# A change to a kernel

A Trainium2 kernel in Tile. Each change is traced through the code before it is run; then its result is given, and at the end why.

## The inputs

From the reference program:

~~~python
D_MODEL = 2048
BATCH = 1
SEQ = 256
DEPTH = 1
DEC_BATCH = 8
DEC_SEQ = 4
PAST_LEN = 2048
PAGE_SIZE = 128
D_MIX = 2 * D_MODEL
D_SSD = D_MIX // 2
SSD_HEAD_DIM = 64
SSD_HEADS = D_SSD // SSD_HEAD_DIM
SSD_GROUPS = 4
SSD_STATE = 128
SSD_CHUNK = 128
CONV_W = 4
CONV_DIM = D_SSD + 2 * SSD_GROUPS * SSD_STATE
D_CM = D_MIX - D_SSD
CM_GROUPS = 16
CM_GROUP_DIM = D_CM // CM_GROUPS
CM_CHUNK = 128
D_FF = -(-(8 * D_MODEL) // (3 * 256)) * 256
D_PLE = 256
D_IN = 2 * D_SSD + 2 * SSD_GROUPS * SSD_STATE + SSD_HEADS + 2 * D_CM
EPS = 1e-6
kernel_name = "hybrid_ssd_chunkmlp_decoder_step"
_first_inputs = setup_inputs
~~~

The reference program's inputs, by name, type and shape:

~~~text
x_prompt: float32 [1, 256, 2048]
x_sample: float32 [8, 4, 2048]
state_ssm: float32 [1, 8, 32, 64, 128]
state_conv: float32 [1, 8, 3, 3072]
p_prompt: float32 [1, 1, 256, 256]
p_sample: float32 [1, 8, 4, 256]
g_mix: float32 [1, 2048]
w_in: float32 [1, 2048, 9248]
conv_w: float32 [1, 4, 3072]
conv_b: float32 [1, 3072]
dt_bias: float32 [1, 32]
a_log: float32 [1, 32]
d_skip: float32 [1, 32]
g_ssd: float32 [1, 2048]
g_cm: float32 [1, 2048]
w_s: float32 [1, 16, 128, 128]
b_s: float32 [1, 16, 128]
w_out: float32 [1, 4096, 2048]
g_ffn: float32 [1, 2048]
w_gate: float32 [1, 2048, 5632]
w_up: float32 [1, 2048, 5632]
w_down: float32 [1, 5632, 2048]
g_pg: float32 [1, 2048]
w_pg: float32 [1, 2048, 2048]
w_ple: float32 [1, 256, 2048]
g_final: float32 [2048]
~~~

## The kernel

This version passes the check below. Parts that the changes do not touch are left out, as marked.

~~~python
import math
from contextlib import ExitStack
import numpy as np
import concourse.bass as bass
import concourse.tile as tile
from concourse import mybir
from concourse._compat import with_exitstack
F32 = mybir.dt.float32
F32R = mybir.dt.float32r
I32 = mybir.dt.int32
AF = mybir.ActivationFunctionType
ALU = mybir.AluOpType
PSUM = bass.MemoryType.PSUM
P = 128
# ... lines 15 to 21 stand in the diff
NVEC = 232
C_T1, C_U, C_I, C_I4, C_RM, C_TS, C_US, C_BM = 0, 128, 256, 384, 416, 424, 552, 680
NCST = 936
@with_exitstack
def hybrid_step(ctx: ExitStack, tc: tile.TileContext, xT, wa, wd, wple, pT, vec, cst, wdt, dtal,
                sconv, h0T, wsT, wsS, bsP, bsS,
                o_y, o_ssmp, o_conv, o_ssms, o_v):
    nc = tc.nc
# ... lines 30 to 39 stand in the diff
        return cp.tile(shape, dt, tag=name, name=name, bufs=bufs)
    def r3(ap, b):
        return ap.rearrange("p (a b) -> p a b", b=b)
    def bc_in(ap, n):
        return ap.unsqueeze(2).to_broadcast([ap.shape[0], ap.shape[1], n])
    def bc_mid(ap, n):
        return ap.unsqueeze(1).to_broadcast([ap.shape[0], n, ap.shape[1]])
    def f32(ap):
        return ap.bitcast(F32)
    def rsqrt_compact(ss, n, eps, name):
        x = small([P, 3], name + "x")
        y = small([P, 3], name + "y")
        t = small([P, 3], name + "t")
        nc.vector.tensor_scalar(x, ss, 1.0 / n, eps, op0=ALU.mult, op1=ALU.add)
        nc.vector.tensor_scalar(t.bitcast(I32), x.bitcast(I32), 1, None, op0=ALU.logical_shift_right)
        nc.vector.tensor_scalar(y.bitcast(I32), t.bitcast(I32), -1, 0x5F3759DF, op0=ALU.mult, op1=ALU.add)
        for _ in range(3):
            nc.vector.tensor_mul(t, y, y)
            nc.vector.scalar_tensor_tensor(t, t, -0.5, x, op0=ALU.mult, op1=ALU.mult)
# ... lines 59 to 80 stand in the diff
    class SumSq:
# ... lines 82 to 95 stand in the diff
        elif const is not None:
            nc.scalar.activation(hi, x, AF.Copy, scale=const)
            nc.vector.scalar_tensor_tensor(lo, x, const, f32(hi), op0=ALU.mult, op1=ALU.subtract)
        else:
            nc.scalar.copy(hi, x)
            nc.vector.tensor_sub(lo, x, f32(hi))
        return hi, lo
    def load(src, k):
        raw = st.tile([P, 2048], F32, tag="raw", name="raw")
        nc.sync.dma_start(raw[:, :k * P], src.rearrange("p k m -> p (k m)"))
        return raw
    def split_w(raw, k0, n):
        w_hi = st.tile([P, 1024], F32R, tag="whi", name="whi")
        w_lo = st.tile([P, 1024], F32R, tag="wlo", name="wlo")
        a, b = w_hi[:, :n * P], w_lo[:, :n * P]
        r = raw[:, k0 * P:(k0 + n) * P]
        nc.scalar.copy(a, r)
        nc.vector.tensor_sub(b, r, f32(a))
        return w_hi, w_lo
    def mm3(ps, w, k, act, first, last):
        hi, lo = act
        wh, wl = w[0][:, k * P:(k + 1) * P], w[1][:, k * P:(k + 1) * P]
# ... lines 118 to 129 stand in the diff
                for i in range(n):
                    mm3(ps, w, i, acts[at], at == 0, at == total - 1)
                    at += 1
        return ps
    vecs = small([P, NVEC], "vec")
    csts = small([P, NCST], "cst")
    dtals = small([P, 64], "dtal")
    scv = small([P, 24, 8, 3], "scv")
    cvo = small([P, 24, 9, 3], "cvo")
    ones = small([P, P], "ones")
    T1, U, ident = (csts[:, c:c + P] for c in (C_T1, C_U, C_I))
    I4 = csts[:, C_I4:C_I4 + 32]
    rmask = csts[:, C_RM:C_RM + 8]
    TsR, UsR = csts[0:32, C_TS:C_TS + P], csts[0:32, C_US:C_US + P]
    Ts, Us = TsR[:, 0:32], UsR[:, 0:32]
# ... lines 145 to 196 stand in the diff
        nc.vector.reciprocal(w, w)
        nc.vector.tensor_mul(w, w, t)
        nc.vector.tensor_mul(s, w, w)
        nc.vector.tensor_scalar_mul(t, s, 1.0 / 17.0)
        for j in (15, 13, 11, 9, 7, 5, 3):
            nc.vector.scalar_tensor_tensor(t, t, 1.0 / j, s, op0=ALU.add, op1=ALU.mult)
        nc.vector.scalar_tensor_tensor(t, t, 1.0, w, op0=ALU.add, op1=ALU.mult)
        nc.vector.tensor_scalar_max(x, x, 0.0)
        nc.vector.scalar_tensor_tensor(dt, t, 2.0, x, op0=ALU.mult, op1=ALU.add)
# ... lines 206 to 211 stand in the diff
        nc.tensor.matmul(ps[:, 64:96], lhsT=UsR, rhs=dtA[0:32, 2], start=True, stop=True)
# ... lines 213 to 226 stand in the diff
        cb = st.tile([P, 315], F32, tag="cbuf", name="cbuf", bufs=2)
        pr, sa = cb[:, 0:259], cb[:, 259:315].rearrange("p (b t) -> p b t", t=7)
        nc.gpsimd.memset(pr[:, 0:3], 0.0)
        nc.gpsimd.tensor_copy(sa[:, :, 0:3], scv[:, i])
        nc.vector.tensor_mul(pr[:, 3:259], ps[:, 0:256], rs[:, 0:256])
        nc.vector.tensor_mul(sa[:, :, 3:7], r3(ps[:, 256:288], 4), r3(rs[:, 256:288], 4))
        nc.gpsimd.tensor_copy(cvo[:, i, 0], pr[:, 256:259])
        nc.gpsimd.tensor_copy(cvo[:, i, 1:9], sa[:, :, 4:7])
# ... lines 235 to 242 stand in the diff
            nc.vector.scalar_tensor_tensor(asm, sa[:, :, j:j + 4], wt[j], asm, op0=ALU.mult, op1=ALU.add)
        nc.scalar.activation(t, a, AF.Tanh)
        nc.vector.scalar_tensor_tensor(a, t, 1.0, a, op0=ALU.add, op1=ALU.mult)
        conv[i] = a
    def ssd_group(g):
        sd = sd_box["pool"]
# ... lines 249 to 382 stand in the diff
        nc.vector.tensor_mul(zr, ps, rs_box["rs"])
        nc.scalar.activation(t, zr, AF.Tanh, scale=0.5)
        nc.vector.scalar_tensor_tensor(zr, t, 1.0, zr, op0=ALU.add, op1=ALU.mult)
# ... lines 386 to 401 stand in the diff
        nc.scalar.activation(t, t, AF.Tanh, scale=GELU_B)
# ... lines 403 to 409 stand in the diff
        v, t = gelu2(ps)
        nv.add(v, scratch=t)
# ... lines 412 to 466 stand in the diff
    def advance(n=1):
        for _ in range(n):
            while side:
                try:
                    next(side[0])
# ... lines 472 to 522 stand in the diff
        ps = mtile([wa[88 + m]], ycat[16:])
# ... lines 524 to 529 stand in the diff
    for half in range(2):
        hid = []
# ... lines 532 to 586 stand in the diff
    c[:, C_T1:C_T1 + P] = i[:, None] <= i[None, :]
    c[:, C_U:C_U + P] = i[:, None] > i[None, :]
    c[:, C_I:C_I + P] = i[:, None] == i[None, :]
    tok = i % 32
    c[:, C_I4:C_I4 + 32] = tok[:, None] == np.arange(32)[None, :]
    c[:, C_RM:C_RM + 8] = (tok // 4)[:, None] == np.arange(8)[None, :]
    a = np.arange(32)
    same = (a[:, None] // 4) == (tok[None, :] // 4)
    c[0:32, C_TS:C_TS + P] = same & (a[:, None] <= tok[None, :])
    c[0:32, C_US:C_US + P] = same & (a[:, None] > tok[None, :])
    c[:, C_BM:C_BM + 256] = ((a[None, :] // 4) == np.arange(8)[:, None]).reshape(1, 256)
    return c
def _tiles(w):
    k, m = w.shape
    return w.reshape(k // P, P, m // P, P).transpose(2, 1, 0, 3)
def _cols(v):
    return v.reshape(-1, P).T
def _layout(a):
    f = {k: np.asarray(v) for k, v in a.items()}
    x = np.concatenate([f["x_prompt"].reshape(256, 2048), f["x_sample"].reshape(32, 2048)])
    p = np.concatenate([f["p_prompt"].reshape(256, 256), f["p_sample"].reshape(32, 256)])
    w_in = f["w_in"][0]
    wi = _tiles(np.concatenate([w_in[:, :5120], w_in[:, 5152:]], axis=1))
# ... lines 610 to 616 stand in the diff
    wple = _tiles(f["w_ple"][0]).reshape(2, 8, P, 2, P).transpose(0, 2, 1, 3, 4).reshape(2, P, 2048)
    cw = f["conv_w"][0].reshape(4, 24, P).transpose(2, 1, 0).reshape(P, 96)
    vec = np.concatenate([_cols(f["g_mix"][0]), _cols(f["g_ffn"][0]), _cols(f["g_pg"][0]), _cols(f["g_final"]),
                          _cols(f["g_ssd"][0]), _cols(f["g_cm"][0]), _cols(np.repeat(f["d_skip"][0], 64)),
                          _cols(f["conv_b"][0]), cw], axis=1)
    dtal = np.broadcast_to(np.concatenate([f["dt_bias"][0], f["a_log"][0]]), (P, 64))
    h0 = f["state_ssm"][0].transpose(3, 0, 1, 2).reshape(P, 2, 4, 4, 512).transpose(3, 1, 0, 2, 4)
    ws = f["w_s"][0]
    bs = f["b_s"][0]
    out = dict(
        xT=x.T.reshape(16, P, NT).transpose(1, 0, 2), wa=wa, wd=wd, wple=wple,
        pT=p.T.reshape(2, P, NT).transpose(1, 0, 2), vec=vec, cst=_consts(),
        wdt=w_in[:, 5120:5152].reshape(16, P, 32).transpose(1, 0, 2), dtal=dtal,
        sconv=f["state_conv"][0].reshape(8, 3, 24, P).transpose(3, 2, 0, 1), h0T=h0,
        wsT=ws.transpose(2, 0, 1), wsS=np.broadcast_to(ws[:, :4, :4], (P, 16, 4, 4)),
        bsP=bs.reshape(1, 2048), bsS=np.broadcast_to(bs[:, :4], (P, 16, 4)),
    )
    return {k: np.ascontiguousarray(v) for k, v in out.items()}
_INS = ["xT", "wa", "wd", "wple", "pT", "vec", "cst", "wdt", "dtal", "sconv", "h0T", "wsT", "wsS", "bsP", "bsS"]
_OUTS = [((P, 16, NT), "float32"), ((P, 2048), "float32"), ((P, 24, 9, 3), "float32"),
         ((4, 2, P, 4, 512), "float32"), ((P, 16, 32), "float32")]
def kernel(**inputs):
# ... lines 639 to 643 left out
    for name in _INS:
        a = lay[name]
        arrays[f"in_{name}_dram"] = a
        args.append(nc.dram_tensor(f"in_{name}_dram", a.shape, mybir.dt.from_np(a.dtype), kind="ExternalInput").ap())
    for i, (shape, dtype) in enumerate(_OUTS):
        dt = mybir.dt.from_np(np.dtype(dtype))
        args.append(nc.dram_tensor(f"out_{i}_dram", shape, dt, kind="ExternalOutput").ap())
# ... lines 651 to 659 left out
    return tuple(np.ascontiguousarray(t) for t in (
        y[:256].reshape(1, 256, 2048), y[256:].reshape(8, 4, 2048), ssm_p, cv[0:1][None], ssm_s, cv[1:][None], vs))
~~~

## The check

Each version is built for the chip and then run in the instruction-level simulator with its race detector on. The run must end, and the outputs must be finite and agree with the reference within bounds. A version can fail by a data race, a semaphore race, a deadlock, NaN or inf, wrong values, a read of memory that it has not written, or a refusal by the build. The simulator fills memory that was never written with NaN and refuses most reads of bytes that still belong to an earlier tile. Tile gives a tile its slot at its first write; tiles of one tag take their slots in the order in which the code first writes them, while other ready work may be reordered; a deadlock over slots is found when the kernel is built. The race detector takes semaphore waits and drains, with what follows from them, as order. Queue order serves between TensorE's matmuls and transposes, except in the row-tile case below; on another engine it does not order a compute instruction's write after an earlier compute instruction's read, whatever the distance. It also counts as data races, when nothing orders them, two engines on one PSUM bank and 32-partition quadrant, reads included; two matmuls from different row tiles of one tiling mode into one bank and quadrant; and two Pool instructions in which different Q7 cores both read or both write the same 16 partitions, the cores being counted from each operand's start partition. A wait on an engine's compute instruction covers its earlier compute instructions. Most reads of SBUF or PSUM bytes last written under another tensor's name are refused, padding included.

## Change 1, to the kernel above

~~~diff
--- before.py
+++ after.py
@@ -15,7 +15,7 @@
 NT = 288
 KD = 16
 EPS = 1e-6
-NSLAB = 80
+NSLAB = 68
 GELU_A = math.sqrt(0.044715)
 GELU_B = math.sqrt(2.0 / math.pi)
 V_MIX, V_FFN, V_PG, V_FIN, V_SSD, V_CM, V_DSK, V_CB, V_CW = 0, 16, 32, 48, 64, 80, 96, 112, 136
@@ -30,10 +30,13 @@
     cp = ctx.enter_context(tc.tile_pool(name="const", bufs=1))
     st = ctx.enter_context(tc.tile_pool(name="stream", bufs=3))
     sp = ctx.enter_context(tc.tile_pool(name="slabs", bufs=NSLAB))
+    box = dict(pool=sp, tag="slab", bufs=NSLAB)
     pa = ctx.enter_context(tc.tile_pool(name="pacc", bufs=3, space=PSUM))
     pb = ctx.enter_context(tc.tile_pool(name="pbig", bufs=5, space=PSUM))
     def slab(dt=F32, name="slab"):
         return sp.tile([P, NT], dt, tag="slab", name=name)
+    def tmp(name):
+        return box["pool"].tile([P, NT], F32, tag=box["tag"], name=name, bufs=box["bufs"])
     def big(name="pb"):
         return pb.tile([P, 512], F32, tag="pb", name=name)
     def small(shape, name, bufs=1, dt=F32):
@@ -59,22 +62,26 @@
             nc.vector.scalar_tensor_tensor(y, t, 1.5, y, op0=ALU.add, op1=ALU.mult)
         return y
     def rep4(pool, ap, eng=None):
-        r = pool.tile([P, P], F32, tag="rep4", name="rep4", bufs=2)
+        r = pool.tile([P, P], F32, tag="rep4", name="rep4", bufs=2 if pool is cp else 5)
         (eng or nc.gpsimd).tensor_copy(r3(r, 32), bc_mid(ap, 4))
         return r
     def rstd_compact(acc, n, eps, name):
+        accs = acc if isinstance(acc, list) else [acc]
         ps = big()
         for c in range(3):
-            lhs = acc[:, c * P:(c + 1) * P] if c < 2 else rep4(cp, acc[:, 256:288], nc.vector)
-            nc.tensor.matmul(ps[:, c:c + 1], lhsT=lhs, rhs=ones[:, 0:1], start=True, stop=True)
+            for i, a in enumerate(accs):
+                lhs = a[:, c * P:(c + 1) * P] if c < 2 else rep4(cp, a[:, 256:288], nc.vector)
+                nc.tensor.matmul(ps[:, c:c + 1], lhsT=lhs, rhs=ones[:, 0:1], start=i == 0, stop=i == len(accs) - 1)
         return rsqrt_compact(ps[:, 0:3], n, eps, name)
-    def bcast_tokens(r):
+    def bcast_tokens(r, keep_psum=False):
         ps = big()
         for c in range(2):
             nc.tensor.matmul(ps[:, c * P:(c + 1) * P], lhsT=r[:, c:c + 1].to_broadcast([P, P]),
                              rhs=ident, start=True, stop=True)
         nc.tensor.matmul(ps[:, 256:288], lhsT=r[0:32, 2:3].to_broadcast([32, P]),
                          rhs=ident[0:32, 0:32], start=True, stop=True)
+        if keep_psum:
+            return ps[:, :NT]
         o = slab(name="rs")
         nc.scalar.copy(o, ps[:, :NT])
         return o
@@ -82,14 +89,15 @@
         def __init__(self):
             self.acc = None
         def add(self, x, scratch=None):
-            s = slab(name="sq") if scratch is None else scratch
+            s = scratch if scratch is not None else tmp("sq") if self.acc is not None else slab(name="sq")
             nc.scalar.activation(s, x, AF.Square)
             if self.acc is None:
                 self.acc = s
             else:
                 nc.gpsimd.tensor_add(self.acc, self.acc, s)
-    def split(x, gain=None, const=None):
-        hi, lo = slab(F32R, "hi"), slab(F32R, "lo")
+    def split(x, gain=None, const=None, make=None):
+        make = make or slab
+        hi, lo = make(F32R, "hi"), make(F32R, "lo")
         if gain is not None:
             nc.scalar.activation(hi, x, AF.Identity, scale=gain)
             nc.vector.scalar_tensor_tensor(lo, x, gain, f32(hi), op0=ALU.mult, op1=ALU.subtract)
@@ -118,12 +126,12 @@
         nc.tensor.matmul(ps, lhsT=wh, rhs=hi, start=first, stop=False)
         nc.tensor.matmul(ps, lhsT=wh, rhs=lo, start=False, stop=False)
         nc.tensor.matmul(ps, lhsT=wl, rhs=hi, start=False, stop=last)
-    def mtile(srcs, acts):
+    def mtile(srcs, acts, loaded=None):
         ps = pa.tile([P, NT], F32, tag="acc", name="acc")
         total, at = len(acts), 0
         for src in srcs:
             k = src.shape[1]
-            raw = load(src, k)
+            raw = loaded.pop(0) if loaded else load(src, k)
             for k0 in range(0, k, 8) if k > 11 else ((0, 6) if k > 8 else (0,)):
                 n = min(8, k - k0) if k > 11 else ((6, k - 6)[k0 > 0] if k > 8 else k)
                 w = split_w(raw, k0, n)
@@ -145,52 +153,82 @@
     bmask = csts[:, C_BM:C_BM + 256]
     def vcol(base, i):
         return vecs[:, base + i:base + i + 1]
+    warm = small([P, 1], "warm")
+    nc.gpsimd.memset(ones, 1.0)
+    nc.scalar.activation(warm, ones[:, 0:1], AF.Exp)
     start = tc.tile_pool(name="start", bufs=1)
     s0 = start.__enter__()
     xin = [s0.tile([P, 4, NT], F32, name=f"xin{q}") for q in range(4)]
     wdts = s0.tile([P, KD, 32], F32, name="wdts")
-    nc.sync.dma_start(vecs, vec)
-    nc.sync.dma_start(xin[0], xT[:, 0:4])
-    for q in range(1, 4):
-        nc.gpsimd.dma_start(xin[q], xT[:, 4 * q:4 * q + 4])
-    nc.gpsimd.dma_start(wdts, wdt)
-    nc.gpsimd.dma_start(csts, cst)
-    nc.gpsimd.dma_start(dtals, dtal)
-    nc.gpsimd.dma_start(scv, sconv)
-    nc.gpsimd.memset(ones, 1.0)
+    gw = s0.tile([P, KD, 32], F32, name="gw")
     cwh = small([P, 120], "cwh")
+    wu = big("warm")
+    for _ in range(14):
+        nc.tensor.matmul(wu[:, 0:P], lhsT=ones, rhs=ones, start=True, stop=True)
+    nc.scalar.dma_start(vecs, vec)
+    first = []
+    for q in range(4):
+        nc.sync.dma_start(xin[q], xT[:, 4 * q:4 * q + 4])
+        raw = st.tile([P, 2048], F32, tag="raw", name="raw")
+        nc.sync.dma_start(raw[:, 0:1024].rearrange("p (m k) -> p m k", m=2),
+                          wa[0:2, :, 4 * q:4 * q + 4].rearrange("m p k j -> p m (k j)"))
+        first.append(raw)
+        if q == 0:
+            nc.sync.dma_start(wdts, wdt)
+    w2 = load(wa[2], KD)
+    nc.sync.dma_start(csts, cst)
+    nc.sync.dma_start(dtals, dtal)
+    nc.sync.dma_start(scv, sconv)
+    xk = [xin[k // 4][:, k % 4] for k in range(KD)]
+    n_act = []
+    ps01 = [pa.tile([P, NT], F32, tag="acc", name="acc") for _ in range(2)]
+    pdt = big("pdt")
+    for q in range(4):
+        n_act += [split(xk[k], gain=vcol(V_MIX, k)) for k in range(4 * q, 4 * q + 4)]
+        w = split_w(first[q], 0, 8)
+        for m in range(2):
+            for k in range(4):
+                mm3(ps01[m], w, 4 * m + k, n_act[4 * q + k], q == 0 and k == 0, q == 3 and k == 3)
+        if q == 0:
+            nc.vector.tensor_mul(gw, wdts, bc_in(vecs[:, V_MIX:V_MIX + 16], 32))
+        for k in range(4):
+            nc.tensor.matmul(pdt[32 * k:32 * k + 32, 0:NT], lhsT=gw[:, 4 * q + k], rhs=xk[4 * q + k],
+                             start=q == 0, stop=q == 3, tile_position=(0, 32 * k))
     nc.vector.tensor_scalar_mul(cwh, vecs[:, V_CB:V_CB + 120], 0.5)
-    xk = [xin[k // 4][:, k % 4] for k in range(KD)]
-    nrm = SumSq()
-    n_act = []
-    for k in range(KD):
-        n_act.append(split(xk[k], gain=vcol(V_MIX, k)))
-        nrm.add(xk[k])
-    gw = s0.tile([P, KD, 32], F32, name="gw")
-    nc.gpsimd.tensor_mul(gw, wdts, bc_in(vecs[:, V_MIX:V_MIX + 16], 32))
-    xrep = s0.tile([P, KD, P], F32, name="xrep")
-    for q in range(4):
-        for r_ in range(4):
-            nc.gpsimd.tensor_copy(xrep[:, 4 * q:4 * q + 4, 32 * r_:32 * r_ + 32], xin[q][:, :, 256:288])
+    def x_sumsq():
+        sq = [s0.tile([P, 4, NT], F32, name=f"sq{q}") for q in range(4)]
+        for q in range(4):
+            nc.scalar.activation(sq[q], xin[q], AF.Square)
+            if q % 2:
+                nc.vector.tensor_add(sq[q - 1], sq[q - 1], sq[q])
+        a = sq[0]
+        nc.vector.tensor_add(a, a, sq[2])
+        nc.vector.tensor_add(a[:, 0:2], a[:, 0:2], a[:, 2:4])
+        nc.vector.tensor_add(a[:, 0], a[:, 0], a[:, 1])
+        return a[:, 0]
     dt = small([P, 3, 32], "dt")
     dtA = small([P, 3, 32], "dtA")
+    dtAh = small([P, 3, 32], "dtAh", dt=F32R)
+    dtAl = small([P, 3, 32], "dtAl", dt=F32R)
+    Ur = small([P, P], "Ur", dt=F32R)
     dec = small([P, 3, 32], "dec")
     Etm = small([P, 2, 32], "Etm")
     dec1 = small([P, 32], "dec1")
     decS = small([P, 8, 32], "decS")
     rs_box = {}
+    def norm_work():
+        rs_box["r"] = rstd_compact(x_sumsq(), 2048.0, EPS, "rm")
     def dt_work():
-        r = rstd_compact(nrm.acc, 2048.0, EPS, "rm")
-        rs_box["rs"] = bcast_tokens(r)
+        df = s0.tile([P, 384], F32, name="dtf")
+        nc.scalar.copy(df[:, 0:NT], pdt[:, 0:NT])
+        nc.vector.tensor_copy(r3(df[:, NT:384], 32), bc_mid(df[:, 256:288], 3))
         pd = big("pd")
         for c in range(3):
-            for k in range(KD):
-                lhs = xk[k][:, c * P:(c + 1) * P] if c < 2 else xrep[:, k]
-                nc.tensor.matmul(pd[:, 32 * c:32 * c + 32], lhsT=lhs, rhs=gw[:, k], start=k == 0, stop=k == KD - 1)
+            nc.tensor.matmul(pd[:, 32 * c:32 * c + 32], lhsT=df[:, c * P:(c + 1) * P], rhs=I4, start=True, stop=True)
         x, t, w, s = (small([P, 3, 32], "dtw" + n) for n in "xtws")
         for c in range(3):
-            nc.vector.scalar_tensor_tensor(x[:, c], pd[:, 32 * c:32 * c + 32], r[:, c:c + 1], dtals[:, 0:32],
-                                           op0=ALU.mult, op1=ALU.add)
+            nc.vector.scalar_tensor_tensor(x[:, c], pd[:, 32 * c:32 * c + 32], rs_box["r"][:, c:c + 1],
+                                           dtals[:, 0:32], op0=ALU.mult, op1=ALU.add)
         nc.vector.scalar_tensor_tensor(t, x, -1.0, x, op0=ALU.mult, op1=ALU.max)
         nc.scalar.activation(t, t, AF.Exp, scale=-1.0)
         nc.vector.tensor_scalar_add(w, t, 2.0)
@@ -206,6 +244,9 @@
         ea = small([P, 32], "ea")
         nc.scalar.activation(ea, dtals[:, 32:64], AF.Exp)
         nc.vector.scalar_tensor_tensor(dtA, dt, -1.0, bc_mid(ea, 3), op0=ALU.mult, op1=ALU.mult)
+        nc.vector.tensor_copy(dtAh, dtA)
+        nc.vector.tensor_sub(dtAl, dtA, f32(dtAh))
+        nc.scalar.copy(Ur, U)
     def decay_work():
         ps = big("pdec")
         nc.tensor.matmul(ps[:, 0:64], lhsT=U, rhs=dtA[:, 0:2], start=True, stop=True)
@@ -213,14 +254,17 @@
         nc.tensor.matmul(ps[:, 96:128], lhsT=T1, rhs=dtA[:, 1], start=True, stop=True)
         nc.tensor.matmul(ps[:, 128:160], lhsT=TsR, rhs=dtA[0:32, 2], start=True, stop=True)
         nc.tensor.matmul(ps[:, 160:192], lhsT=ones, rhs=dtA[:, 1], start=True, stop=True)
+        nc.scalar.activation(dec.rearrange("p a b -> p (a b)"), ps[:, 0:96], AF.Exp)
+        nc.scalar.activation(Etm.rearrange("p a b -> p (a b)"), ps[:, 96:160], AF.Exp)
+        nc.scalar.activation(dec1, ps[:, 160:192], AF.Exp)
+    def decay_sample():
+        ps = big("pdec")
         for b in range(8):
             nc.tensor.matmul(ps[:, 192 + 32 * b:224 + 32 * b], lhsT=rmask[0:32, b:b + 1].to_broadcast([32, P]),
                              rhs=dtA[0:32, 2], start=True, stop=True)
-        nc.scalar.activation(dec.rearrange("p a b -> p (a b)"), ps[:, 0:96], AF.Exp)
-        nc.scalar.activation(Etm.rearrange("p a b -> p (a b)"), ps[:, 96:160], AF.Exp)
-        nc.scalar.activation(dec1, ps[:, 160:192], AF.Exp)
         nc.scalar.activation(decS.rearrange("p a b -> p (a b)"), ps[:, 192:448], AF.Exp)
     sd_box = {}
+    ssd_done = set()
     conv = {}
     def conv_tile(i, ps):
         rs = rs_box["rs"]
@@ -235,8 +279,8 @@
         a, t = slab(name="cva"), slab(name="cvt")
         asm = r3(a[:, 256:288], 4)
         wt = [cwh[:, 24 + 4 * i + j:25 + 4 * i + j] for j in range(4)]
-        nc.vector.tensor_scalar(a[:, 0:256], pr[:, 0:256], wt[0], cwh[:, i:i + 1], op0=ALU.mult, op1=ALU.add)
-        nc.vector.tensor_scalar(asm, sa[:, :, 0:4], wt[0], cwh[:, i:i + 1], op0=ALU.mult, op1=ALU.add)
+        nc.scalar.activation(a[:, 0:256], pr[:, 0:256], AF.Identity, scale=wt[0], bias=cwh[:, i:i + 1])
+        nc.gpsimd.tensor_scalar(asm, sa[:, :, 0:4], wt[0], cwh[:, i:i + 1], op0=ALU.mult, op1=ALU.add)
         for j in range(1, 4):
             nc.vector.scalar_tensor_tensor(a[:, 0:256], pr[:, j:j + 256], wt[j], a[:, 0:256],
                                            op0=ALU.mult, op1=ALU.add)
@@ -249,134 +293,154 @@
         def T(shape, name, bufs=1, dtp=F32):
             return sd.tile(shape, dtp, tag=name, name=name, bufs=bufs)
         xs = [conv[4 * g + j] for j in range(4)]
-        Bf, Cf = conv[16 + g], conv[20 + g]
+        Bf, Cf = conv.pop(16 + g), conv.pop(20 + g)
         hs = slice(8 * g, 8 * g + 8)
+        def cols(ap, c):
+            return ap[:, c * P:(c + 1) * P]
+        def make_R(c, hb):
+            rh, rl = T([P, 512], "Rh", 2, F32R), T([P, 512], "Rl", 2, F32R)
+            k = 8 * g + 4 * hb
+            nc.gpsimd.tensor_mul(r3(rh, P), bc_mid(T1, 4), bc_in(f32(dtAh[:, c, k:k + 4]), P))
+            for i in range(4):
+                nc.scalar.activation(cols(rl, i), T1, AF.Identity, scale=f32(dtAl[:, c, k + i:k + i + 1]))
+            return rh, rl
+        def seg(R):
+            ps = big()
+            nc.tensor.matmul(ps, lhsT=Ur, rhs=R[0], start=True, stop=False)
+            nc.tensor.matmul(ps, lhsT=Ur, rhs=R[1], start=False, stop=True)
+            M = T([P, 512], "M", 4)
+            nc.scalar.activation(M, ps, AF.Exp)
+            return M
+        def mask(M, c):
+            nc.vector.tensor_mul(r3(M, P), r3(M, P), bc_mid(cbm[:, c], 4))
+        def x_tm(src, c):
+            ps = big()
+            for j in range(4):
+                nc.tensor.transpose(cols(ps, j), src[j], ident)
+            xd = T([P, 512], "xdt", 3)
+            nc.vector.tensor_mul(r3(xd, 64), r3(ps, 64), bc_in(dt[:, c, hs], 64))
+            xw = T([P, 512], "xw", 2)
+            nc.gpsimd.tensor_mul(r3(xw, 64), r3(xd, 64), bc_in(dec[:, c, hs], 64))
+            return xd, xw
+        def y_chunk(c, xd, M, yoE):
+            py = big()
+            for j in range(4):
+                for e in range(2):
+                    h = 2 * j + e
+                    nc.tensor.matmul(py[64 * e:64 * e + 64, j * P:(j + 1) * P], lhsT=xd[:, h * 64:h * 64 + 64],
+                                     rhs=cols(M[h // 4], h % 4), start=True, stop=yoE is None)
+                if yoE is not None:
+                    nc.tensor.matmul(cols(py, j), lhsT=cols(yoE, j), rhs=ident, start=False, stop=True)
+            for j in range(4):
+                o = cols(xs[j], c)
+                nc.vector.scalar_tensor_tensor(o, o, vcol(V_DSK, 4 * g + j), cols(py, j), op0=ALU.mult, op1=ALU.add)
+        def scaled(ps, e):
+            o = T([P, 512], "yoE", 2)
+            nc.vector.tensor_mul(r3(o, 64), r3(ps, 64), bc_in(Etm[:, e, hs], 64))
+            return o
+        def new_states(q):
+            for i in range(4):
+                b = 4 * q + i
+                bm = T([P, P], "bm", 4, F32R)
+                nc.scalar.activation(bm, f32(bst), AF.Identity, scale=rmask[:, b:b + 1])
+                ps = big()
+                nc.tensor.matmul(ps, lhsT=bm, rhs=xst, start=True, stop=True)
+                nc.vector.tensor_add(h0[q][:, i], h0[q][:, i], ps)
+            nc.gpsimd.dma_start(o_ssms[g, q], h0[q])
+        def decay_h0(q):
+            for i in range(4):
+                hh = h0[q][:, i]
+                nc.gpsimd.tensor_mul(r3(hh, 64), r3(hh, 64), bc_in(decS[:, 4 * q + i, hs], 64))
         h0 = []
         for q in range(2):
             t = T([P, 4, 512], "h0", 2)
             nc.gpsimd.dma_start(t, h0T[g, q])
             h0.append(t)
+        brep = rep4(sd, Bf[:, 256:288])
+        R0 = [make_R(0, hb) for hb in range(2)]
+        xrep = [rep4(sd, xs[j][:, 256:288]) for j in range(4)]
+        yield
         ps = big()
         for c in range(2):
-            nc.tensor.matmul(ps[:, c * P:(c + 1) * P], lhsT=Bf[:, c * P:(c + 1) * P], rhs=Cf[:, c * P:(c + 1) * P],
-                             start=True, stop=True)
+            nc.tensor.matmul(cols(ps, c), lhsT=cols(Bf, c), rhs=cols(Cf, c), start=True, stop=True)
         nc.tensor.matmul(ps[0:32, 256:288], lhsT=Bf[:, 256:288], rhs=Cf[:, 256:288], start=True, stop=True)
         cbm = T([P, 2, P], "cbm")
         cbs = T([32, 32], "cbs")
         nc.vector.tensor_mul(cbm, r3(ps[:, 0:256], P), bc_mid(T1, 2))
         nc.vector.tensor_mul(cbs, ps[0:32, 256:288], Ts)
+        M0 = [seg(r) for r in R0]
         ps = big()
         for c in range(2):
-            nc.tensor.transpose(ps[:, c * P:(c + 1) * P], Bf[:, c * P:(c + 1) * P], ident)
-        nc.tensor.transpose(ps[:, 256:384], rep4(sd, Bf[:, 256:288]), ident)
+            nc.tensor.transpose(cols(ps, c), cols(Bf, c), ident)
+        nc.tensor.transpose(cols(ps, 2), brep, ident)
         btm = T([P, 256], "btm")
         nc.scalar.copy(btm, ps[:, 0:256])
         bst = T([P, P], "bst", dtp=F32R)
         nc.scalar.copy(bst, ps[:, 256:384])
         nc.vector.tensor_sub(bst[64:128], ps[64:128, 256:384], f32(bst[64:128]))
+        xd0, xw0 = x_tm([cols(x, 0) for x in xs], 0)
+        R1 = [make_R(1, hb) for hb in range(2)]
+        for m in M0:
+            mask(m, 0)
         yield
-        Ms = {}
-        xdt = {}
-        S0 = None
-        for c in range(2):
-            ps = big()
-            for j in range(4):
-                nc.tensor.transpose(ps[:, j * P:(j + 1) * P], xs[j][:, c * P:(c + 1) * P], ident)
-            xd = T([P, 512], "xdt", 2)
-            nc.vector.tensor_mul(r3(xd, 64), r3(ps, 64), bc_in(dt[:, c, hs], 64))
-            xw = T([P, 512], "xw", 1)
-            nc.gpsimd.tensor_mul(r3(xw, 64), r3(xd, 64), bc_in(dec[:, c, hs], 64))
-            xdt[c] = xd
-            for hb in range(2):
-                R = T([P, 512], "R", 2)
-                nc.gpsimd.tensor_mul(r3(R, P), bc_mid(T1, 4), bc_in(dtA[:, c, 8 * g + 4 * hb:8 * g + 4 * hb + 4], P))
-                ps = big()
-                nc.tensor.matmul(ps, lhsT=U, rhs=R, start=True, stop=True)
-                M = T([P, 512], "M", 3)
-                nc.scalar.activation(M, ps, AF.Exp)
-                nc.vector.tensor_mul(r3(M, P), r3(M, P), bc_mid(cbm[:, c], 4))
-                Ms[hb] = M
-            yield
-            yoE = None
-            if c == 1:
-                ps = big()
-                nc.tensor.matmul(ps, lhsT=Cf[:, P:2 * P], rhs=S0, start=True, stop=True)
-                yoE = T([P, 512], "yoE")
-                nc.vector.tensor_mul(r3(yoE, 64), r3(ps, 64), bc_in(Etm[:, 0, hs], 64))
-            ps = big()
-            nc.tensor.matmul(ps, lhsT=btm[:, c * P:(c + 1) * P], rhs=xw, start=True, stop=True)
-            if c == 0:
-                S0 = T([P, 512], "S0")
-                nc.scalar.copy(S0, ps)
-            else:
-                nc.gpsimd.tensor_mul(r3(S0, 64), r3(S0, 64), bc_in(dec1[:, hs], 64))
-                nc.vector.tensor_add(S0, S0, ps)
-                nc.gpsimd.dma_start(o_ssmp[:, 512 * g:512 * g + 512], S0)
-            py = big()
-            for j in range(4):
-                for e in range(2):
-                    h = 2 * j + e
-                    nc.tensor.matmul(py[64 * e:64 * e + 64, j * P:(j + 1) * P], lhsT=xdt[c][:, h * 64:h * 64 + 64],
-                                     rhs=Ms[h // 4][:, (h % 4) * P:(h % 4) * P + P], start=True, stop=c == 0)
-                if c == 1:
-                    nc.tensor.matmul(py[:, j * P:(j + 1) * P], lhsT=yoE[:, j * P:(j + 1) * P], rhs=ident,
-                                     start=False, stop=True)
-            for j in range(4):
-                o = xs[j][:, c * P:(c + 1) * P]
-                nc.vector.scalar_tensor_tensor(o, o, vcol(V_DSK, 4 * g + j), py[:, j * P:(j + 1) * P],
-                                               op0=ALU.mult, op1=ALU.add)
-            yield
+        M1 = [seg(r) for r in R1]
+        xd1, xw1 = x_tm([cols(x, 1) for x in xs], 1)
+        ps = big()
+        nc.tensor.matmul(ps, lhsT=cols(btm, 0), rhs=xw0, start=True, stop=True)
+        S = T([P, 512], "S")
+        nc.scalar.copy(S, ps)
+        for m in M1:
+            mask(m, 1)
         Rs = T([32, 8, 32], "Rs")
         nc.gpsimd.tensor_mul(Rs, bc_mid(Ts, 8), bc_in(dtA[0:32, 2, hs], 32))
+        yield
+        y_chunk(0, xd0, M0, None)
+        ps = big()
+        nc.tensor.matmul(ps, lhsT=cols(Cf, 1), rhs=S, start=True, stop=True)
+        yoE = scaled(ps, 0)
+        nc.gpsimd.tensor_mul(r3(S, 64), r3(S, 64), bc_in(dec1[:, hs], 64))
+        ps = big()
+        nc.tensor.matmul(ps, lhsT=cols(btm, 1), rhs=xw1, start=True, stop=True)
+        nc.vector.tensor_add(S, S, ps)
+        nc.gpsimd.dma_start(o_ssmp[:, 512 * g:512 * g + 512], S)
         ps = big()
         nc.tensor.matmul(ps[0:32, 0:256], lhsT=Us, rhs=Rs.rearrange("p a b -> p (a b)"), start=True, stop=True)
         Msm = T([32, 8, 32], "Msm")
         nc.scalar.activation(Msm.rearrange("p a b -> p (a b)"), ps[0:32, 0:256], AF.Exp)
+        xdr, xwr = x_tm(xrep, 2)
+        Cb = T([P, 8, 32], "Cb")
+        nc.gpsimd.tensor_mul(Cb, bc_mid(Cf[:, 256:288], 8), bmask.rearrange("p (a b) -> p a b", b=32))
         nc.gpsimd.tensor_mul(Msm, Msm, bc_mid(cbs, 8))
-        ps = big()
-        for j in range(4):
-            nc.tensor.transpose(ps[:, j * P:(j + 1) * P], rep4(sd, xs[j][:, 256:288]), ident)
-        xdr = T([P, 512], "xdt", 2)
-        nc.vector.tensor_mul(r3(xdr, 64), r3(ps, 64), bc_in(dt[:, 2, hs], 64))
-        xwr = T([P, 512], "xw", 1)
-        nc.gpsimd.tensor_mul(r3(xwr, 64), r3(xdr, 64), bc_in(dec[:, 2, hs], 64))
+        yield
+        y_chunk(1, xd1, M1, yoE)
+        po = big()
+        for b in (0, 2, 4, 6, 1, 3, 5, 7):
+            q = 32 * (b // 2)
+            nc.tensor.matmul(po[q:q + 32, :], lhsT=Cb[:, b], rhs=h0[b // 4][:, b % 4], start=b % 2 == 0,
+                             stop=b % 2 == 1, tile_position=(0, q))
+        yoS = scaled(po, 1)
         xst = T([P, 512], "xst", dtp=F32R)
         nc.scalar.copy(xst, xwr)
         for q in (32, 96):
             nc.gpsimd.tensor_sub(xst[q:q + 32], xwr[q:q + 32], f32(xst[q:q + 32]))
-        Cb = T([P, 8, 32], "Cb")
-        nc.gpsimd.tensor_mul(Cb, bc_mid(Cf[:, 256:288], 8), bmask.rearrange("p (a b) -> p a b", b=32))
+        decay_h0(0)
         yield
-        po = big()
-        for b in (0, 2, 4, 6, 1, 3, 5, 7):
-            q = 32 * (b // 2)
-            nc.tensor.matmul(po[q:q + 32, :], lhsT=Cb[:, b], rhs=h0[b // 4][:, b % 4], start=b % 2 == 0, stop=b % 2 == 1, tile_position=(0, q))
-        yoS = T([P, 512], "yoE")
-        nc.vector.tensor_mul(r3(yoS, 64), r3(po, 64), bc_in(Etm[:, 1, hs], 64))
         py = big()
         for j in range(4):
             for e in range(2):
                 h = 2 * j + e
                 nc.tensor.matmul(py[64 * e:64 * e + 64, j * 32:j * 32 + 32], lhsT=xdr[0:32, h * 64:h * 64 + 64],
                                  rhs=Msm[:, h], start=True, stop=False, tile_position=(0, 64 * e))
-            nc.tensor.matmul(py[:, j * 32:j * 32 + 32], lhsT=yoS[:, j * P:(j + 1) * P], rhs=I4, start=False, stop=True)
+            nc.tensor.matmul(py[:, j * 32:j * 32 + 32], lhsT=cols(yoS, j), rhs=I4, start=False, stop=True)
         for j in range(4):
             o = xs[j][:, 256:288]
             nc.vector.scalar_tensor_tensor(o, o, vcol(V_DSK, 4 * g + j), py[:, j * 32:j * 32 + 32],
                                            op0=ALU.mult, op1=ALU.add)
+        new_states(0)
+        decay_h0(1)
         yield
-        for q in range(2):
-            for i in range(4):
-                b = 4 * q + i
-                bm = T([P, P], "bm", 2, F32R)
-                nc.vector.tensor_scalar_mul(bm, f32(bst), rmask[:, b:b + 1])
-                ps = big()
-                nc.tensor.matmul(ps, lhsT=bm, rhs=xst, start=True, stop=True)
-                hh = h0[q][:, i]
-                nc.gpsimd.tensor_mul(r3(hh, 64), r3(hh, 64), bc_in(decS[:, b, hs], 64))
-                nc.vector.tensor_add(hh, hh, ps)
-            nc.gpsimd.dma_start(o_ssms[g, q], h0[q])
-            yield
+        new_states(1)
+        ssd_done.add(g)
     ycat = [None] * 32
     def z_tile(i, ps, grp):
         zr, t = slab(name="zr"), slab(name="zt")
@@ -386,16 +450,17 @@
         y = conv[i]
         nc.gpsimd.tensor_mul(y, y, zr)
         grp.add(y, scratch=t)
-    def y_norm(g, grp):
-        r = rstd_compact(grp.acc, 512.0, 4.0 * EPS, "rg")
+    def y_norm_a(g, grp):
+        return g, rstd_compact(grp.acc, 512.0, 4.0 * EPS, "rg")
+    def y_norm_b(g, r):
         rb = bcast_tokens(r)
         for j in range(4):
             i = 4 * g + j
             y = conv.pop(i)
-            nc.gpsimd.tensor_mul(y, y, rb)
+            nc.vector.tensor_mul(y, y, rb)
             ycat[i] = split(y, gain=vcol(V_SSD, i))
     def gelu2(ps):
-        v, t = slab(name="ge"), slab(name="gt")
+        v, t = slab(name="ge"), tmp("gt")
         nc.vector.tensor_mul(v, ps, rs_box["rs"])
         nc.scalar.activation(t, v, AF.Square, scale=GELU_A)
         nc.vector.scalar_tensor_tensor(t, t, 1.0, v, op0=ALU.add, op1=ALU.mult)
@@ -403,7 +468,7 @@
         nc.vector.scalar_tensor_tensor(v, t, 1.0, v, op0=ALU.add, op1=ALU.mult)
         return v, t
     vS = small([P, KD, 32], "vS")
-    sS = small([P, KD, 32], "sS")
+    sS_box = [None]
     vv = {}
     ss = {}
     def v_tile(i, ps, nv):
@@ -412,55 +477,62 @@
         nc.gpsimd.tensor_scalar_mul(vS[:, i], v[:, 256:288], vcol(V_CM, i))
         nc.gpsimd.tensor_scalar_mul(v[:, 0:256], v[:, 0:256], vcol(V_CM, i))
         vv[i] = v
-    def spatial(nv, mp):
+    def spatial_weights(mp):
         bss = mp.tile([P, KD, 4], F32, name="bss")
         wss = mp.tile([P, KD, 4, 4], F32, name="wss")
+        w = mp.tile([P, KD, P], F32, name="wsr")
+        b = mp.tile([P, KD, P], F32, name="bsr")
         nc.gpsimd.dma_start(bss, bsS)
         nc.gpsimd.dma_start(wss, wsS)
-        wsr, bsr = [], []
-        for q in range(4):
-            w = mp.tile([P, 4, P], F32, tag="wsr", name="wsr", bufs=2)
-            nc.gpsimd.dma_start(w, wsT[:, 4 * q:4 * q + 4])
-            nc.gpsimd.tensor_mul(w, w, bc_mid(T1, 4))
-            b = mp.tile([P, 4, P], F32, tag="bsr", name="bsr", bufs=2)
-            nc.gpsimd.dma_start(b, bsP[0:1, 512 * q:512 * q + 512].partition_broadcast(P))
-            wsr.append(w)
-            bsr.append(b)
-            if q == 0:
-                r = rstd_compact(nv.acc, 2048.0, 4.0 * EPS, "rv")
-                rb = bcast_tokens(r)
-                nc.vector.tensor_mul(vS, vS, bc_mid(rb[:, 256:288], KD))
-                nc.gpsimd.dma_start(o_v, vS)
-                v4 = vS.rearrange("p g (b t) -> p g b t", t=4)
-                s4 = sS.rearrange("p g (b t) -> p g b t", t=4)
-                tm = mp.tile([P, KD, 8], F32, name="tm")
-                for t in range(4):
-                    o = s4[:, :, :, t]
-                    for s_ in range(t + 1):
-                        w_ = bc_in(wss[:, :, t, s_], 8)
-                        nc.gpsimd.tensor_mul(tm, v4[:, :, :, s_], w_)
-                        nc.gpsimd.tensor_add(o, tm, o if s_ else bc_in(bss[:, :, t], 8))
-            for gi in range(4):
-                g = 4 * q + gi
-                v = vv.pop(g)
-                ps = big()
-                for c in range(2):
-                    nc.tensor.transpose(ps[:, c * P:(c + 1) * P], v[:, c * P:(c + 1) * P], ident)
-                vt = slab(name="vt")
-                nc.vector.tensor_mul(r3(vt[:, 0:256], P), r3(ps[:, 0:256], P), bc_in(r[:, 0:2], P))
-                ps = big()
-                for c in range(2):
-                    nc.tensor.matmul(ps[:, c * P:(c + 1) * P], lhsT=vt[:, c * P:(c + 1) * P], rhs=w[:, gi],
-                                     start=True, stop=True)
-                s = slab(name="s")
-                nc.vector.tensor_add(r3(s[:, 0:256], P), r3(ps[:, 0:256], P), bc_mid(b[:, gi], 2))
-                ss[g] = s
-                if gi % 2 == 1:
-                    yield
-    def u_tile(i, ps):
-        u, _ = gelu2(ps)
+        nc.gpsimd.dma_start(w, wsT)
+        nc.gpsimd.dma_start(b.rearrange("p a b -> p (a b)"), bsP[0:1].partition_broadcast(P))
+        nc.gpsimd.tensor_mul(w, w, bc_mid(T1, KD))
+        return bss, wss, w, b
+    def spatial(nv, mp, bss, wss, w, b):
+        sS = sS_box[0] = mp.tile([P, KD, 32], F32, name="sS")
+        r = rstd_compact(nv.acc, 2048.0, 4.0 * EPS, "rv")
+        vts = {}
+        def to_tokens(g):
+            v = vv.pop(g)
+            ps = big()
+            for c in range(2):
+                nc.tensor.transpose(ps[:, c * P:(c + 1) * P], v[:, c * P:(c + 1) * P], ident)
+            vts[g] = slab(name="vt")
+            nc.vector.tensor_mul(r3(vts[g][:, 0:256], P), r3(ps[:, 0:256], P), bc_in(r[:, 0:2], P))
+        def mix(g):
+            vt = vts.pop(g)
+            ps = big()
+            for c in range(2):
+                nc.tensor.matmul(ps[:, c * P:(c + 1) * P], lhsT=vt[:, c * P:(c + 1) * P], rhs=w[:, g],
+                                 start=True, stop=True)
+            ss[g] = slab(name="s")
+            nc.vector.tensor_add(r3(ss[g][:, 0:256], P), r3(ps[:, 0:256], P), bc_mid(b[:, g], 2))
+        yield
+        for g in range(2):
+            to_tokens(g)
+        rb = bcast_tokens(r)
+        nc.vector.tensor_mul(vS, vS, bc_mid(rb[:, 256:288], KD))
+        nc.gpsimd.dma_start(o_v, vS)
+        v4 = vS.rearrange("p g (b t) -> p g b t", t=4)
+        s4 = sS.rearrange("p g (b t) -> p g b t", t=4)
+        tm = mp.tile([P, KD, 8], F32, name="tm")
+        for t in range(4):
+            o = s4[:, :, :, t]
+            for s_ in range(t + 1):
+                nc.gpsimd.tensor_mul(tm, v4[:, :, :, s_], bc_in(wss[:, :, t, s_], 8))
+                nc.gpsimd.tensor_add(o, tm, o if s_ else bc_in(bss[:, :, t], 8))
+        yield
+        for g in range(2, KD, 2):
+            mix(g - 2)
+            to_tokens(g)
+            mix(g - 1)
+            to_tokens(g + 1)
+            yield
+        mix(KD - 2)
+        mix(KD - 1)
+    def u_tile(i, u):
         s = ss.pop(i)
-        nc.gpsimd.tensor_copy(s[:, 256:288], sS[:, i])
+        nc.gpsimd.tensor_copy(s[:, 256:288], sS_box[0][:, i])
         nc.gpsimd.tensor_mul(u, u, s)
         ycat[16 + i] = split(u, const=0.5)
     side = []
@@ -472,51 +544,88 @@
                     break
                 except StopIteration:
                     side.pop(0)
-    order = list(range(16, 24)) + list(range(16))
+    order = []
+    for g in range(4):
+        order += [16 + g, 20 + g] + list(range(4 * g, 4 * g + 4))
+    wait = []
     for m, i in enumerate(order):
-        ps = mtile([wa[m]], n_act)
+        ps = ps01[m] if m < 2 else mtile([wa[m]], n_act, [w2] if m == 2 else None)
         if m == 0:
+            norm_work()
+        if m == 2:
+            rs_box["rs"] = bcast_tokens(rs_box["r"])
+        wait.append((i, ps))
+        if m >= 2:
+            for t in wait:
+                conv_tile(*t)
+            wait = []
+        if m == 2:
             dt_work()
-        conv_tile(i, ps)
-        if m == 1:
             start.__exit__(None, None, None)
             sd_pool = tc.tile_pool(name="ssd", bufs=1)
             sd_box["pool"] = sd_pool.__enter__()
+        if m == 3:
             decay_work()
+        if m == 4:
+            decay_sample()
         if i < 16 and i % 4 == 3:
             side.append(ssd_group(i // 4))
         advance(1)
     nc.gpsimd.dma_start(o_conv, cvo)
+    pend = None
     for g in range(4):
         grp = SumSq()
         for j in range(4):
             i = 4 * g + j
             ps = mtile([wa[24 + i]], n_act)
-            advance(2)
-            if j == 3 and g == 3:
-                advance(100)
+            advance(1)
+            while g not in ssd_done:
+                advance(1)
             z_tile(i, ps, grp)
-        y_norm(g, grp)
+            if j == 1 and pend:
+                mid = y_norm_a(*pend)
+            if j == 2 and pend:
+                y_norm_b(*mid)
+        pend = (g, grp)
     advance(100)
+    nv = SumSq()
+    for i in range(2):
+        ps = mtile([wa[56 + i]], n_act)
+        v_tile(i, ps, nv)
+        if i == 0:
+            mid = y_norm_a(*pend)
+    y_norm_b(*mid)
     sd_pool.__exit__(None, None, None)
     hp = ctx.enter_context(tc.tile_pool(name="hp", bufs=1))
     h = hp.tile([P, KD, NT], F32, name="h")
+    mlp_pool = tc.tile_pool(name="mlp", bufs=1)
+    mp = mlp_pool.__enter__()
+    sw = spatial_weights(mp)
+    box.update(pool=hp, tag="tmp", bufs=9)
     for q in range(4):
         nc.gpsimd.dma_start(h[:, 4 * q:4 * q + 4], xT[:, 4 * q:4 * q + 4])
     for m in range(KD):
         ps = mtile([wa[40 + m]], ycat[:16])
         nc.vector.tensor_add(h[:, m], h[:, m], ps)
-    nv = SumSq()
-    for i in range(KD):
+    for i in range(2, KD):
         ps = mtile([wa[56 + i]], n_act)
         v_tile(i, ps, nv)
-    side.append(spatial(nv, hp))
+    side.append(spatial(nv, mp, *sw))
+    us = []
     for i in range(KD):
         ps = mtile([wa[72 + i]], n_act)
+        us.append(gelu2(ps)[0])
         advance(1)
-        if i == 0:
-            advance(1)
-        u_tile(i, ps)
+        while us and ss and i - len(us) + 1 in ss:
+            k = i - len(us) + 1
+            u_tile(k, us.pop(0))
+    advance(100)
+    for k in range(KD - len(us), KD):
+        u_tile(k, us.pop(0))
+    mlp_pool.__exit__(None, None, None)
+    fp = ctx.enter_context(tc.tile_pool(name="ffn", bufs=12))
+    def extra(dt, name):
+        return fp.tile([P, NT], dt, tag="extra", name=name)
     nf = SumSq()
     f_act = []
     for m in range(KD):
@@ -524,6 +633,23 @@
         nc.vector.tensor_add(h[:, m], h[:, m], ps)
         f_act.append(split(h[:, m], gain=vcol(V_FFN, m)))
         nf.add(h[:, m])
+    ple = []
+    def embedding():
+        pin = hp.tile([P, 2, NT], F32, name="pin")
+        nc.gpsimd.dma_start(pin, pT)
+        p_act = [split(pin[:, k]) for k in range(2)]
+        for q in range(2):
+            raw = st.tile([P, 2048], F32, tag="raw", name="raw")
+            nc.sync.dma_start(raw, wple[q])
+            for c in range(2):
+                w = split_w(raw, 8 * c, 8)
+                for j in range(4):
+                    ps = big()[:, 0:NT]
+                    for k in range(2):
+                        mm3(ps, w, 2 * j + k, p_act[k], k == 0, k == 1)
+                    o = slab(name="ple")
+                    nc.scalar.copy(o, ps)
+                    ple.append(o)
     ng = SumSq()
     g_act = []
     rs = None
@@ -532,55 +658,60 @@
         for m in range(22):
             mm = 22 * half + m
             pg = mtile([wa[104 + 2 * mm]], f_act)
+            pu = None
             if rs is None:
-                rs = bcast_tokens(rstd_compact(nf.acc, 2048.0, EPS, "rf"))
-            G, t, u = slab(name="G"), slab(name="Gt"), slab(name="Up")
+                r = rstd_compact(nf.acc, 2048.0, EPS, "rf")
+                pu = mtile([wa[105 + 2 * mm]], f_act)
+                rs = bcast_tokens(r)
+            G, t, u = tmp("G"), tmp("Gt"), tmp("Up")
             nc.vector.tensor_mul(G, pg, rs)
             nc.scalar.activation(t, G, AF.Tanh, scale=0.5)
             nc.vector.scalar_tensor_tensor(G, t, 1.0, G, op0=ALU.add, op1=ALU.mult)
-            pu = mtile([wa[105 + 2 * mm]], f_act)
+            if pu is None:
+                pu = mtile([wa[105 + 2 * mm]], f_act)
             nc.vector.scalar_tensor_tensor(u, pu, 0.5, rs, op0=ALU.mult, op1=ALU.mult)
             nc.gpsimd.tensor_mul(u, u, G)
-            hid.append(split(u))
+            hid.append(split(u, make=extra if m >= 16 else None))
         for m in range(KD):
             ps = mtile([wd[half, m, :, 0:11], wd[half, m, :, 11:22]], hid)
             nc.vector.tensor_add(h[:, m], h[:, m], ps)
             if half == 1:
                 g_act.append(split(h[:, m], gain=vcol(V_PG, m)))
                 ng.add(h[:, m])
-    pin = hp.tile([P, 2, NT], F32, name="pin")
-    nc.gpsimd.dma_start(pin, pT)
-    p_act = [split(pin[:, k]) for k in range(2)]
-    ple = []
-    for q in range(2):
-        raw = st.tile([P, 2048], F32, tag="raw", name="raw")
-        nc.sync.dma_start(raw, wple[q])
-        for c in range(2):
-            w = split_w(raw, 8 * c, 8)
-            for j in range(4):
-                ps = pa.tile([P, NT], F32, tag="acc", name="acc")
-                for k in range(2):
-                    mm3(ps, w, 2 * j + k, p_act[k], k == 0, k == 1)
-                o = slab(name="ple")
-                nc.scalar.copy(o, ps)
-                ple.append(o)
+                if m == 9:
+                    embedding()
     no = SumSq()
-    rs = None
+    wait, rs = [], None
     for m in range(KD):
-        ps = mtile([wa[192 + m]], g_act)
+        wait.append(mtile([wa[192 + m]], g_act))
+        if m == 0:
+            r = rstd_compact(ng.acc, 2048.0, EPS, "rp")
+            continue
         if rs is None:
-            rs = bcast_tokens(rstd_compact(ng.acc, 2048.0, EPS, "rp"))
-        G = slab(name="pgG")
-        nc.vector.tensor_mul(G, ps, rs)
-        nc.scalar.activation(G, G, AF.Tanh, scale=0.5)
-        nc.vector.scalar_tensor_tensor(G, G, 1.0, ple[m], op0=ALU.add, op1=ALU.mult)
-        nc.vector.scalar_tensor_tensor(h[:, m], G, 0.5, h[:, m], op0=ALU.mult, op1=ALU.add)
-        no.add(h[:, m], scratch=G)
-    rs = bcast_tokens(rstd_compact(no.acc, 2048.0, EPS, "ro"))
-    for m in range(KD):
-        nc.vector.scalar_tensor_tensor(h[:, m], h[:, m], vcol(V_FIN, m), rs, op0=ALU.mult, op1=ALU.mult)
-        if m % 2 == 1:
-            nc.sync.dma_start(o_y[:, m - 1:m + 1], h[:, m - 1:m + 1])
+            rs = bcast_tokens(r)
+        for k in range(m + 1 - len(wait), m + 1):
+            ps = wait.pop(0)
+            G = tmp("pgG")
+            nc.vector.tensor_mul(G, ps, rs)
+            nc.scalar.activation(G, G, AF.Tanh, scale=0.5)
+            nc.vector.scalar_tensor_tensor(G, G, 1.0, ple[k], op0=ALU.add, op1=ALU.mult)
+            nc.vector.scalar_tensor_tensor(h[:, k], G, 0.5, h[:, k], op0=ALU.mult, op1=ALU.add)
+            if k < KD - 1:
+                no.add(h[:, k], scratch=G)
+            else:
+                nc.scalar.activation(G, h[:, k], AF.Square)
+            nc.gpsimd.tensor_scalar_mul(h[:, k], h[:, k], vcol(V_FIN, k))
+    r = rstd_compact([no.acc, G], 2048.0, EPS, "ro")
+    rs = bcast_tokens(r, keep_psum=True)
+    rp = slab(name="rsb")
+    nc.scalar.copy(rp, rs)
+    for q in range(8):
+        hq = h[:, 2 * q:2 * q + 2]
+        if q % 3 == 2:
+            nc.gpsimd.tensor_mul(hq, hq, bc_mid(rp, 2))
+        else:
+            nc.vector.tensor_mul(hq, hq, bc_mid(rs, 2))
+        (nc.sync if q % 2 else nc.scalar).dma_start(o_y[:, 2 * q:2 * q + 2], hq)
 def _consts():
     c = np.zeros((P, NCST), np.float32)
     i = np.arange(P)
@@ -610,7 +741,8 @@
     z, xbc, u, v = wi[0:16], wi[16:40], wi[40:56], wi[56:72]
     wo = f["w_out"][0]
     gu = np.stack([_tiles(f["w_gate"][0]), _tiles(f["w_up"][0])], axis=1).reshape(88, P, 16, P)
-    wa = np.concatenate([xbc[16:], xbc[:16], z, _tiles(wo[:2048]), v, u, _tiles(wo[2048:]), gu,
+    xbc = xbc[[t for g in range(4) for t in [16 + g, 20 + g] + list(range(4 * g, 4 * g + 4))]]
+    wa = np.concatenate([xbc, z, _tiles(wo[:2048]), v, u, _tiles(wo[2048:]), gu,
                          _tiles(f["w_pg"][0])])
     dn = f["w_down"][0]
     wd = np.stack([_tiles(dn[:2816]), _tiles(dn[2816:])])
~~~

### Trace

1. Hunks in order.
- `NSLAB` goes 80 to 68. `tmp` draws from `box`, which is first the slab pool.
- `rep4` bufs become 5 in the ssd pool. `rstd_compact` takes a list, `bcast_tokens` gets `keep_psum`, and `SumSq.add`, `split(make=)` and `mtile(loaded=)` are extended.
- Startup: warm-up matmuls, x and the first weights in quarters through `raw`, `ps01` and `pdt` (column tiles 0/32/64/96), `x_sumsq`.
- `dt_work` reads `pdt` through `df`. `dtAh`, `dtAl` and `Ur` are new, and `decay_sample` is split off.
- The conv first tap moves to ScalarE and Pool. `ssd_group` is reordered with new tags Rh, Rl and more buffers for M(4), xdt(3), xw(2), yoE(2), bm(4).
- `y_norm` is split in two, `gelu2` takes its scratch from `tmp`, and `spatial` is rewritten with a `mlp` pool.
- The main loop interleaves the xbc order and runs two v tiles before the last `y_norm_b`. `box` then moves to hp (9 buffers).
- FFN has an `extra` pool (12) and `embedding` runs at m == 9. The tail is reordered, and host `xbc` is permuted.

2. Startup slots. `raw` has 3 buffers and receives first[0..3], then `w2`. The DMA into first[3] needs first[0] released by `split_w(first[0], 0, 8)`, which waits only for its own DMA; `w2` needs first[1] likewise. Nothing that frees these needs `csts`, queued behind them. The rearranged load puts m in blocks of 512 columns, and `4 * m + k` addresses them. Pacc holds two `ps01` tiles of 3.

3. `pdt`: does quarter 1 add, rather than overwrite? For k = 0..3 the outputs are partitions 32k..32k+31, one quadrant each, with `start=q == 0`. One `first_mm` per quadrant clears only that bank × quadrant, as the Trainium skill's PSUM page states. `I4` then sums the four quadrants: row r meets column r % 32, which is the head. Columns 288:384 of `df` are three copies of 256:288, so the c = 2 operand is fully written.

4. Host order: `order` and the permuted `xbc` use the same list, 16+g, 20+g, 4g..4g+3, so `wa[m]` matches tile i. The `conv_tile` calls for m = 0 and 1 run at m == 2, after `bcast_tokens` writes `rs`.

5. Space: slabs 68 × 1152 = 78336 bytes, stream about 48 KiB, ssd tags about 60 KiB, constants about 17 KiB; the total is near 202 KiB against about 208 usable. The later pools, hp with mlp and then hp with ffn, sum to less.

6. With 12 fewer slabs, does every phase fit 68? Take the z phase first. Before the last group's norm the live slabs include `n_act` (16 hi + 16 lo = 32), since `mtile([wa[72 + i]], n_act)` still reads them; `rs_box["rs"]` (1), read by every `gelu2`; and the conv tiles not yet normalised. In z group 3, `y_norm_b(2)` turns 4 conv tiles into 8 ycat slabs: 32 + 1 + 16 ycat + 8 conv + the group's accumulator and transients stays below 68.

7. After the z loop: `for i in range(2): ps = mtile([wa[56 + i]], n_act); v_tile(i, ps, nv)`. At this point `box` still says `pool=sp, tag="slab"`, because `box.update(pool=hp, ...)` comes later. Trip 0 therefore takes two slabs, `ge` and `gt`. `nv.add(v, scratch=t)` finds `self.acc` None and keeps gt0 as `nv.acc`. `vv[0] = v` keeps ge0 until `to_tokens`. Trip 1 takes ge1 and gt1; gt1 is free after the Pool add. Lasting: ge0, gt0, ge1 = 3. Group 3's own accumulator is free after `y_norm_a`.

8. Now `y_norm_b(*mid)` for g = 3. Live: n_act 32, ycat of groups 0..2 24, rs 1, the three of step 7, conv tiles 12..15 4; sum 64. `rb = bcast_tokens(r)` makes 65. Running j by hand, with rb held:
- j = 0: hi, lo reach 67; y12 then goes, 66.
- j = 1: 68, then 67.
- j = 2: hi takes slot 68 and lo would need a 69th.

9. Correction in favour of the kernel: the four `nc.vector.tensor_mul(y, y, rb)` need no new slot, so they may be scheduled ahead, and rb goes early. The count then starts from 64: j = 0 reaches 66, falls to 65; j = 1 67, 66; j = 2 68, 67; j = 3 has hi at 68 and lo at 69. y15 cannot go first, since `lo` is computed from it: `nc.vector.scalar_tensor_tensor(lo, x, gain, f32(hi), ...)`. One slot is short even on the kindest schedule.

10. Can some other ready work free a slab? n_act is held by the v and u matmuls up to `wa[87]`. Later v tiles need a `ge` slab, first written after this `lo` in the tag's order, so they cannot drain and the u tiles are not reached. The ycat slabs are held by `mtile([wa[40 + m]], ycat[:16])` for m up to 15, each of which needs ycat[15], the blocked pair. v0 and v1 are held by the transposes in `spatial`, which read only v and `ident` but whose `pb` tiles are first written after the one of its `rstd_compact`; that one needs all of `nv.acc`, hence v2..v15. rs is held by those same gelus. gt0 is that accumulator. Every holder waits for the missing slot: a cycle. Even with the pair done, 32 + 32 + 1 + 3 = 68 would fill the pool exactly.

11. Other tight places. At the u tail, 32 + 1 + 30 ycat + u + s + a new pair = 67, which fits. In `embedding` at m == 9, g_act 20, accumulator 1, hid slabs 32 (12 more in `extra`) and p_act 4 make 57, so eleven ple fit. The last five results can wait in five `pb` banks, so the matmuls end and free p_act, and the down matmuls m = 10..15 can then run and free hid. That one resolves by reordering; step 8 has no such exit.

12. PSUM rule at the end: `rs` stays in a bank read by VectorE, while ScalarE's copy to `rp` reads the same bank. Tile orders two engines on one bank. Pool reads `rp`, in SBUF, so it touches no PSUM.

13. Weighing: the startup, dt and ordering changes close on their lines. The slab count at the last `y_norm_b` needs 69 slots against 68 with every favourable reordering allowed, and no release is independent of it. The forecast is a slot deadlock found when the kernel is built.

Verdict before the run: it deadlocks (chance of passing: 9 in 100).

### Result

The version deadlocked.

~~~text
DeadlockException: Deadlock detected!
Tile lo_4551 (needed by I-4553, InstTensorScalarPtr from kernel.py::103) is waiting for a slot of tag 'slab' of pool 'slabs' (bufs=68); all of that tag's slots are held by cva_2881, ge_4427, ge_4517, gt_4428, hi_126, hi_130, hi_134, hi_138, hi_175, hi_179, hi_183, hi_187, hi_223, hi_227, hi_231, hi_235, hi_271, hi_275, hi_279, hi_283, hi_3654, hi_3659, hi_3664, hi_3669, hi_3968, hi_3973, hi_3978, hi_3983, hi_4282, hi_4287, hi_4292, hi_4297, hi_4535, hi_4540, hi_4545, hi_4550, lo_127, lo_131, lo_135, lo_139, lo_176, lo_180, lo_184, lo_188, lo_224, lo_228, lo_232, lo_236, lo_272, lo_276, lo_280, [cut]
Tile whi_4758 (needed by I-4760, InstTensorCopy from kernel.py::120) is waiting for a slot of tag 'whi' (without tag= or offset=, a tile's tag is its name) of pool 'stream' (bufs=3); all of that tag's slots are held by whi_4606, whi_4666, whi_4726.
Tile raw_4936 (needed by I-4937, InstDMACopy from kernel.py::113) is waiting for a slot of tag 'raw' (without tag= or offset=, a tile's tag is its name) of pool 'stream' (bufs=3); all of that tag's slots are held by raw_4756, raw_4816, raw_4876.
If the tiles on a line above must be live at the same time, raise bufs= for their tag or give some of them another tag.
  line 783, in kernel: with tile.TileContext(nc) as tc:
~~~

## Trying a fix

Steps 8 to 10 found this: `lo_4551`, needed by I-4553, is the 69th slab against 68. The holders include `cva_2881` (y15), `ge_4427`, `ge_4517`, accumulator `gt_4428`, and `hi_4550`; their list is cut. The `whi` and `raw` lines follow from it. Tile 1's gelu must start after `y_norm_b`, with its scratch in hp.

~~~diff
--- before.py
+++ after.py
@@ -592,6 +592,6 @@
     for i in range(2):
         ps = mtile([wa[56 + i]], n_act)
-        v_tile(i, ps, nv)
         if i == 0:
+            v_tile(i, ps, nv)
             mid = y_norm_a(*pend)
     y_norm_b(*mid)
@@ -603,4 +603,5 @@
     sw = spatial_weights(mp)
     box.update(pool=hp, tag="tmp", bufs=9)
+    v_tile(1, ps, nv)
     for q in range(4):
         nc.gpsimd.dma_start(h[:, 4 * q:4 * q + 4], xT[:, 4 * q:4 * q + 4])
~~~

Before the last `y_norm_b` 63 slabs now live; its last pair reaches 68, then y15 goes and `ge` of tile 1 makes 68 again. Its `gt` lies in hp. The w_out tiles need no slab and free 32. Tile 1's `ps` holds one of three accumulator banks meanwhile, without a cycle. SBUF does not grow. The risk left is a later fault that this one hid: space near the limit, the exact slab count in `embedding`, or a race. Chance of passing: 77 in 100.

The patched version passed the check.

The pass confirms that 68 slabs suffice once `gelu2` of tile 1 waits, and that no further slot deadlock or race lay behind; it does not confirm the live counts, and the patched version was not run on a chip. The patch cures the fault. It gives up that gelu's overlap with `y_norm_b`, while the matmul stays ahead. "must start after `y_norm_b`, with its scratch in hp" is too strong: more slabs would also serve where SBUF has room. By the count the scratch could also be a slab in the patched order, since the w_out matmuls free slabs without waiting for it.

## Why change 1 failed

A tag deadlocks when all its slots are held by tiles none of which can be released before the tile that waits for a slot is written. The message gives the waiting tile and the holders, and step 10 gives why none of them can be released. Before the change two things protected these lines. The tag had 80 slots, and every v tile came after both the last `y_norm` and the w_out matmuls that release `ycat[:16]`.

On a chip. The build stops while the instructions are being ordered, so no program exists and nothing reaches a chip.

The trace in hindsight. The forecast was right, by the true cause. Step 9 decided it: its start of 64 and the missing slot at j = 3 recount exactly.

Step 5 is false. "stream about 48 KiB" omits `cbuf` (2 × 1260 bytes), and "constants about 17 KiB" is at least 19 KiB from the printed `small` tiles (about 18 KiB) and the two `rep4` buffers of `cp` (1 KiB). The total is therefore between 206 and 207 KiB, not "near 202 KiB". That leaves less than 2 KiB, so a sum in bytes was due.

The result confirms the cycle of step 10. The patched version keeps 68 slabs and passes, so the u tail and `embedding` of step 11 do fit or resolve at that size; its single counts stay unshown. No step leaned on a left-out line for the finding.

To carry over. When a change cuts a tag's buffers and also moves work earlier, count the live tiles at each new overlap, granting the kindest reordering, and check whether any holder can be released without the tile that waits.
